# A change to a kernel

A Trainium2 kernel in raw Bass. Each change is traced through the code before it is run; then its result is given, and at the end why.

## The inputs

From the reference program:

~~~python
D_MODEL = 1024
BATCH = 1
SEQ = 512
DEPTH = 1
HEAD_DIM = 64
MIX_WIDTH = D_MODEL
N_GROUPS = 4
GROUP_WIDTH = MIX_WIDTH // N_GROUPS
HEADS_PER_GROUP = GROUP_WIDTH // HEAD_DIM
FOX_HEADS = HEADS_PER_GROUP
MOBA_HEADS = HEADS_PER_GROUP
SB_HEADS = HEADS_PER_GROUP
SWA_HEADS = HEADS_PER_GROUP
SWA_KV_HEADS = SWA_HEADS // 2
SWA_KV_WIDTH = SWA_KV_HEADS * HEAD_DIM
QUERY_BLOCK = 128
MOBA_BLOCK = 256
MOBA_TOPK = 3
MOBA_QUERY_CHUNK = 32
SWA_WINDOW = 128
NUM_BUCKETS = 32
REL_MAX_DISTANCE = 1024
RMS_EPS = 1e-6
FORGET_BIAS_INIT = 2.0
NEG_INF = -1e30
ATTN_SCALE = HEAD_DIM ** -0.5
SPLIT_SIZES = (
    GROUP_WIDTH, GROUP_WIDTH, GROUP_WIDTH, FOX_HEADS, GROUP_WIDTH,
    GROUP_WIDTH, GROUP_WIDTH, GROUP_WIDTH, GROUP_WIDTH,
    GROUP_WIDTH, GROUP_WIDTH, GROUP_WIDTH, GROUP_WIDTH,
    GROUP_WIDTH, SWA_KV_WIDTH, SWA_KV_WIDTH, GROUP_WIDTH,
)
IN_WIDTH = sum(SPLIT_SIZES)
N_NSA_HEADS = 8
N_KV_HEADS = 2
GQA_GROUP = N_NSA_HEADS // N_KV_HEADS
N_BRANCHES = 3
def setup_inputs(seed=0):
    out = dict(first_inputs(seed))
    for name, value in second_inputs(seed + 1).items():
        if name != "x":
            out[name + "_2"] = value
    return out
def setup_inputs(seed=0):
    import zlib
    import numpy as np
    out = dict(_drawn_inputs(seed))
    spreads = {}
    factors = {'norm_gain': 5.256,
     'b_forget': 5.201,
     'fox_qk_gain': 8.0,
     'moba_qk_gain': 8.0,
     'swa_qk_gain': 8.0,
     'sinks': 64.0,
     'rel_bias': 6.99,
     'cmp_pos_k_2': 64.0,
     'gmlp_ln_b_2': 200.0,
     'rel_bias_2': 39.853,
     'norm_mix_pre_2': 8.0,
     'norm_mix_post_2': 21.85,
     'norm_ffn_pre_2': 8.0,
     'norm_ffn_post_2': 25.487,
     'cmp_w1_k_2': 8.0,
     'cmp_w2_k_2': 8.0,
     'cmp_pos_v_2': 8.0,
     'cmp_w1_v_2': 7.229,
     'cmp_w2_v_2': 4.146,
     'gmlp_ln_g_2': 64.0,
     'gmlp_b_s_2': 53.232}
    for name, (base, spread) in spreads.items():
        noise = np.random.default_rng([zlib.crc32(name.encode()), seed]).standard_normal(out[name].shape)
        drawn = base * np.exp(spread * noise) if base else spread * noise
        out[name] = jnp.asarray(drawn.astype(out[name].dtype))
    for name, factor in factors.items():
        out[name] = (out[name] * factor).astype(out[name].dtype)
    return out
~~~

## The kernel

This version passes the check below. Parts that the changes do not touch are left out, as marked.

~~~python
from contextlib import ExitStack
import numpy as np
import concourse.bass as bass
from concourse import mybir
F32 = mybir.dt.float32
F32R = mybir.dt.float32r
BF16 = mybir.dt.bfloat16
ALU = mybir.AluOpType
ACT = mybir.ActivationFunctionType
AX = mybir.AxisListType
P = 128
SEQ = 512
D = 1024
NT = SEQ // P
KD = D // P
HD = 64
EPS = 1e-6
LN_EPS = 1e-5
MASK = -1e30
FLOOR = -1e29
QSCALE = HD ** -0.5
FF = 2816
NCMP = 31
RING = 6
FQ, FV, FG = 0, 512, 772
MQ, MV, MG = 1028, 1540, 1796
SQ_, SV, SG_ = 2052, 2564, 2820
WQ, WG = 3076, 3588
# ... lines 29 to 39 left out
W_OUT = [[(0, 512)], [(512, 512)]]
GU_CHUNKS = FF // 256
DOWN_TILES = FF // P
HALVES = {"out2": (1, 0)}
FULL = [[(3, 0, 4)], [(2, 0, 3), (0, 0, 1)], [(1, 0, 2)]]
BAND = [[(1, 0, 2), (2, 1, 2)], [(3, 2, 2), (0, 0, 1)]]
KEYS = [[0], [1, 3], [2]]
KEY_COLS = {0: 0, 1: 512, 3: 896, 2: 1024}
POS = {3: 0, 2: 1, 0: 2, 1: 3}
def rel_bucket_of(dist, max_distance):
    half = 16
    d = np.maximum(dist, 0)
    ratio = np.log(np.maximum(d, half).astype(np.float32) / np.float32(half)).astype(np.float32)
    large = half + (ratio / np.float32(np.log(max_distance / half)) * np.float32(half)).astype(np.int32)
    return np.where(d < half, d, np.minimum(large, 31))
def one_hot(dist, valid, max_distance):
    out = np.zeros((33, len(dist)), np.float32)
    b = rel_bucket_of(dist, max_distance)
    out[b[valid], np.nonzero(valid)[0]] = 1.0
    out[32, ~valid] = MASK
    return out
# ... lines 61 to 80 left out
    for phase, chunks in (("in1", CHUNKS1), ("out1", W_OUT), ("in2", CHUNKS2), ("out2", W_OUT)):
# ... lines 82 to 88 left out
        for part in range(2):
# ... lines 90 to 97 left out
def halves(phase):
    return HALVES.get(phase, (0, 1))
def k_tile(phase, n):
    return 4 * halves(phase)[n // 4] + n % 4
def make_timeline(first, n_slots):
    tl = []
    def hi_lo(s):
        if s + 4 < n_slots:
            tl.append(("split", s + 4))
    def mm(phase, c, n, per=1):
        for j in range(per):
            hi_lo(first[phase, c] + n * per + j)
        tl.append(("mm", phase, c, n))
# ... lines 111 to 113 left out
    def at(tick, *steps):
        queue[tick] += list(steps)
    def softmax_head(tick, name, h, plan, lag_t=2, lag_o=4):
        for g in range(len(plan)):
            at(tick + g, ("S", name, h, g))
            at(tick + g + lag_t, ("T", name, h, g))
            at(tick + g + lag_o, ("O", name, h, g))
    for name, tick in (("fox", 8), ("moba", 24), ("swa", 48)):
        step = 2 if name == "fox" else 1
# ... lines 123 to 145 left out
    def flush(tick, *product):
        order = lambda x: 0.5 if x[:2] == ("qt", "cmp") else rank[x[0]]
        steps = sorted(queue[tick], key=order)
        tl.extend(x for x in steps if order(x) <= 1)
        if product:
            mm(*product)
            if product[2] == KD - 1:
                tl.append(("ev", *product[:2]))
        tl.extend(x for x in steps if order(x) > 1)
        queue[tick] = []
    def out_product(phase, after, begun):
        hf = halves(phase)[1]
        for c in range(2):
            for n in range(KD):
                if c == 0 and n == begun and after:
                    tl.extend(("gx", phase, t, hf) for t in range(2))
                if c or n >= begun:
                    mm(phase, c, n)
                if c == 0 and 1 <= n < 3:
                    for t in ((0,), (1, 2, 3))[n - 1]:
                        if after and t < 2:
                            tl.append(("gx", phase, t + 2, hf))
                        tl.append(("xt", phase, t, hf))
                if c == 1 and after:
                    if n == 3:
                        tl.extend(("gx", after, t, 0) for t in range(NT))
                    for t in {4: (0,), 5: (1, 2), 6: (3,)}.get(n, ()):
                        tl.append(("xt", after, t, 0))
            if phase == "out1" or c == 0:
                tl.append(("ev", phase, c))
            if phase == "out2" and c == 0:
                tl.extend(("sqa", t) for t in range(NT))
# ... lines 178 to 180 left out
        for hf in range(2):
# ... lines 182 to 198 left out
    for tick in range(64, 80):
        if 68 <= tick < 68 + begun:
            flush(tick, "out1", 0, tick - 68)
        else:
            flush(tick)
        if tick in (64, 65):
            for t in (2 * (tick - 64), 2 * (tick - 64) + 1):
                tl.append(("xt", "out1", t, 0))
    out_product("out1", "in2", begun)
    tl.append(("windows",))
    for t in range(NT):
        at(8 + t, ("qt", "cmp", t))
        at(21 + t, ("qt", "slc", t))
        at(16 + t, ("qt", "q", t))
        at(24 + t, ("qt", "win", t))
    at(13, ("blocks",))
    at(15, ("hidden", 0))
    at(20, ("hidden", 1))
    at(21, ("cmpkv",))
    at(24, ("gates",))
    rank.update({"blocks": 5, "hidden": 6, "cmpkv": 7, "gates": -5, "CS": 3, "CS_b": 1.5, "CT": 1, "CO": 0})
    for i in range(NT):
        at(25 + i, ("CS", i))
        at(26 + i, ("CS_b", i))
        at(27 + i, ("CT", i))
        at(28 + i, ("CO", i))
    for h in range(16):
        softmax_head(29 + 3 * h, "slc" if h < 8 else "win", h % 8, FULL)
    rank.update({"gm_w": 8, "gm_b": 8, "gm_a": 9, "gm": 10})
    at(33, ("gelu", 0))
    at(41, ("gelu", 1))
    rank["gelu"] = 6
    at(48, ("gm_w", 0))
# ... lines 232 to 237 left out
    for c in range(len(CHUNKS2)):
        for k in range(KD):
# ... lines 240 to 242 left out
            if c == 0 and k < 3:
                for t in ((0,), (1,), (2, 3))[k]:
                    tl.append(("xt", "in2", t, 1))
                    if t < 2:
                        tl.append(("gx", "in2", t + 2, 1))
                if k == 2:
                    for t in range(NT):
                        tl.append(("sq", "in2", t))
                    tl.append(("ms", "in2", 0))
                    tl.append(("cmp_bias",))
    begun = 0
    for tick in range(40, 200):
        if tick >= 68 and tick % 4 == 0 and begun < 1 and queue[tick]:
            flush(tick, "out2", 0, begun)
            begun += 1
        else:
            flush(tick)
        if 62 <= tick < 62 + NT:
            tl.append(("xt", "out2", tick - 62, 1))
    out_product("out2", None, begun)
    mix = [[("sq", "mix", t), ("ms", "mix", t)] for t in range(NT)]
    post = [[("post", "mix", t)] for t in range(NT)]
    sq_gu = [[("sq", "gu", t), ("ms", "gu", t)] for t in range(NT)]
    gx_gu = [[("gx", "gu", t, 0), ("gx", "gu", t, 1)] for t in range(NT)]
    for steps in (mix[0], mix[1], post[0], mix[2], mix[3], post[1], sq_gu[0], post[2], sq_gu[1], gx_gu[0], post[3], sq_gu[2]):
        tl.extend(steps)
    for t in range(NT):
        for hf in range(2):
            if t + 1 < NT:
                tl.append(gx_gu[t + 1][hf])
            tl.append(("xt", "gu", t, hf))
        if t == 0:
            tl.extend(sq_gu[3])
    for c in range(GU_CHUNKS):
        for k in range(KD):
            mm("gu", c, k)
        tl.append(("ev", "gu", c))
    for kt in range(2):
        tl.append(("act", kt))
    for kt in range(DOWN_TILES):
        if kt + 2 < DOWN_TILES:
            tl.append(("act", kt + 2))
        mm("down", kt, 0, 2)
    ffn = [[("sq", "ffn", t), ("ms", "ffn", t)] for t in range(NT)]
    post = [[("post", "ffn", t)] for t in range(NT)]
    for steps in (ffn[0], ffn[1], post[0], ffn[2], post[1], ffn[3], post[2], post[3]):
        tl.extend(steps)
    return tl
def hybrid_two_block_kernel(nc, a, c, out):
    groups, first, n_slots = slots_and_groups()
    timeline = make_timeline(first, n_slots)
    nth, seen = {}, {}
    def kind(step):
        k = step[0]
        return {"S": "sc", "Z": "sc", "C": "sc", "CS": "sc", "hidden": "sc", "gm": "sc", "cmpkv": "sc",
                "T": "tr", "F": "tr", "CT": "tr", "qt": "tr", "gm_w": "tr",
                "OS": "o", "O": "o", "CO": "o", "qa": "ms", "gm_a": "ms"}.get(k, k)
    def by_pool(step):
        return step[1] == "in1" and step[3] == 1
    for step in timeline:
        k_ = "gx_pool" if step[0] == "gx" and by_pool(step) else kind(step)
        nth[step] = seen.get(k_, 0)
        seen[k_] = nth[step] + 1
    with ExitStack() as ctx:
        def sem(name):
            return ctx.enter_context(nc.semaphore(name))
        BASE = 16512
        def at(name, kb, shape, dtype=F32):
            return nc.alloc_sbuf_tensor_at(name, [P] + shape, dtype, offset=BASE + int(kb * 1024))
        XT = at("XT", 0, [KD, 2, SEQ], F32R)
        WR = at("WR", 32, [RING, 2, 512], F32R)
        RAW = at("RAW", 56, [2, 4, 512])
        R1 = at("R1", 72, [NT, D])
        R2 = at("R2", 88, [NT, D])
        ident = at("ident_sb", 104, [P])
# ... lines 318 to 327 left out
        prob = at("prob", 124, [2, 1280])
# ... lines 329 to 398 left out
        psum = ctx.enter_context(nc.psum_tensor("psum", [P, 8, 512], F32))
        MM = [psum[:, i, :] for i in range(4)]
        SC = [psum[:, 4, :], psum[:, 5, :]]
        TR = psum[:, 6, :]
        OB = psum[:, 7, :]
        XB = [psum[:, 4 + i, :] for i in range(4)]
        WINDOWS = psum[:, 6:8, :].rearrange("p b n -> p (b n)")
        SET = [[psum[:, i, :] for i in range(4)], [psum[:, 4 + i, :] for i in range(4)]]
        rows_d = nc.dram_tensor("rows_scratch", [20, 640], F32, kind="Internal").ap()
        rep_d = nc.dram_tensor("rep_scratch", [20, P, 640], F32, kind="Internal").ap()
        repb_d = nc.dram_tensor("repb_scratch", [4, P, 384], F32, kind="Internal").ap()
# ... lines 410 to 442 left out
        hot_r = sem("cmp_hots_copied")
# ... lines 444 to 448 left out
        xt_lo = sem("xt_lo")
        qn_done = sem("qk_normed")
        s_cmp = sem("cmp_hots_landed")
        cmp_in = sem("cmp_bias_in_psum")
# ... lines 453 to 455 left out
        tr_in = sem("transposes_in_psum")
        tr_out = sem("transposes_out_of_psum")
        o_in = sem("o_in_psum")
        o_out = sem("o_out_of_psum")
# ... lines 460 to 476 left out
        cs_exp = sem("cmp_exp")
# ... lines 478 to 482 left out
        def group_cols(phase, chunk):
            return {"in1": CHUNKS1, "out1": W_OUT, "in2": CHUNKS2, "out2": W_OUT}[phase][chunk]
        weights = {"in1": a["w_in"], "out1": a["w_out"], "in2": a["w_in_2"], "out2": a["w_out_2"],
                   "gu": a["w_gate_up_2"], "down": a["w_down_2"]}
        def evac_engine(phase, chunk, t):
            if phase == "out1":
                return "dve"
            return "act" if t % 2 == 0 else "dve"
        ev_count = {}
        n_act = n_dve = 0
        for step in timeline:
# ... lines 494 to 503 left out
        def wait_evacuated(eng, step):
            eng.wait_ge(ev_act, ev_count[step][0])
            eng.wait_ge(ev_dve, ev_count[step][1])
        HEADS = {"fox": (FULL, 4), "moba": (FULL, 4), "swa": (BAND, 4), "slc": (FULL, 8), "win": (FULL, 8)}
        def prev_head(name, h):
            if h:
                return (name, h - 1)
            return {"fox": None, "moba": ("fox", 3), "swa": ("sb", 3), "slc": ("cmp", 3), "win": ("slc", 7)}[name]
        def last_o(head):
            name, h = head
            if name == "sb":
                return ("OS", h)
            if name == "cmp":
                return ("CO", h)
            return ("O", name, h, len(HEADS[name][0]) - 1)
        def head_index(name, h):
            return {"fox": 0, "moba": 4, "swa": 12, "slc": 0, "win": 8}[name] + h
        def segments(plan, g):
            col = 0
            n = sum(len(x) for x in plan[:g])
            for i, j, m in plan[g]:
                yield i, j, m, col, n
                col += m * P
                n += 1
        def width(plan, g):
            return P * sum(m for _, _, m in plan[g])
        GROUP_AT = [0, 512, 1024]
        KINDS1 = {"fox": 0, "moba": 1, "sb": 2, "swa": 3}
        def q_of(name, h):
            e = 64 * (h % 2)
            if name in KINDS1:
                return qkT1[e:e + 64, KINDS1[name] % 2, h // 2, :]
            return qS[:, h, :]
        def k_of(name, h, x=0):
            e = 64 * (h % 2)
            if name in KINDS1:
                return qkT1[e:e + 64, KINDS1[name] % 2, 2 + h // 2, :]
            return kS[0 if name == "slc" else 1][:, x, h // 4, :]
        def v_of(name, h, j):
            if name in ("slc", "win"):
                return V2[:, j, 0 if name == "slc" else 1, :], h // 4
            if name == "swa":
                return V1[:, j, 768:896], h // 2
            lo = 256 * KINDS1[name] + P * (h // 2)
            return V1[:, j, lo:lo + P], h % 2
        def bias_of(name, h, i, m):
            if name == "fox":
                return fox_c[:, h, 0:m * P]
            if name == "moba":
                return bias_moba[:, h, 384 - P * i:512]
            if name == "swa":
                return bias_swa[:, h, 256 - m * P:256]
            return bias_t5[:, h, 384 - P * i:512]
        def q_ready(name):
            return {"slc": ("qt", "q", 3), "win": ("qt", "win", 3)}.get(name, ("qt", name, 3))
        high_index = {}
        for step in timeline:
# ... lines 561 to 563 left out
        for step in timeline:
# ... lines 565 to 568 left out
            def copy(o, i):
                if phase == "out2":
                    return eng.activation(o, i, ACT.Copy) if act_ else eng.tensor_copy(o, i)
                r = rr[:, t:t + 1]
                return eng.activation(o, i, ACT.Copy, scale=r) if act_ else eng.tensor_scalar(o, i, r, None, ALU.mult)
# ... lines 574 to 612 left out
        def wait_bank(eng, phase, ch, t):
            if t < NT - 1:
                eng.wait_ge(bank_full, (NT - 1) * order4.index(("mm", phase, ch, KD - 1)) + t + 1)
            else:
                eng.wait_ge(w_used, first[phase, ch] + KD)
        def by_dve(step):
            return step[3] == 1
        def take_transposed(eng, step):
            _, name, h, g = step
            w = width(HEADS[name][0], g)
            eng.wait_ge(tr_in, nth[step] + 1)
            prev = prev_head(name, h)
            if prev is not None:
                same = prev[0] in HEADS and HEADS[prev[0]][0] is HEADS[name][0]
                eng.wait_ge(o_in, nth[("O", *prev, g) if same else last_o(prev)] + 1)
            dst, src = probT[:, GROUP_AT[g]:GROUP_AT[g] + w], TR[:, 0:w]
            (eng.activation(dst, src, ACT.Copy) if eng is nc.scalar else eng.tensor_copy(dst, src)).then_inc(tr_out, 1)
        def xt_bank(step):
            _, phase, t, hf = step
            if (phase, hf) in (("in1", 0), ("in1", 1), ("out1", 0), ("out2", 1)):
                return ("mm", (2 * t + hf) % 4 if phase == "in1" else t)
            return ("xb", (2 * t + hf) % 4 if phase == "gu" else (t % 2 if phase == "in2" else t))
        xt_before, by_bank = {}, {}
        for step in timeline:
            if step[0] == "xt":
                xt_before[step] = by_bank.get(xt_bank(step))
                by_bank[xt_bank(step)] = step
        def wait_rows(eng, phase, hf, count):
            eng.wait_ge(count, nth["xt", phase, 3, hf] + 1)
        o_heads = {}
        n_heads = 0
        for step in timeline:
# ... lines 645 to 647 left out
        o_total1 = o_heads[last_o(("swa", 3))]
        block = ctx.enter_context(nc.Block())
        @block.sync
        def _(sp):
            def bcast(dst, src, n):
                return sp.dma_start(dst, src.rearrange("o n -> o n").broadcast_to([P, n]))
            x_v = a["x"].rearrange("o (t p) d -> p (o t) d", p=P)
            raw_count = [0, 0]
            def load_group(g):
# ... lines 657 to 660 left out
                W = weights[phase]
# ... lines 662 to 674 left out
            def load_tables():
                sp.dma_start(tab1[0:32, :], a["rel_bias"]).then_inc(s_tab, 16)
                sp.dma_start(tab2[0:32, :], a["rel_bias_2"]).then_inc(s_tab, 16)
                for name, lo, n in (("hot_full", 0, 640), ("hot_band", 640, 384), ("hot_t5", 1024, 640)):
                    sp.dma_start(hots[0:33, lo:lo + n], c[name]).then_inc(s_tab, 16)
            def small_loads():
                sp.dma_start(tri_raw[:, 0:512], c["tri_ones"]).then_inc(s_const, 16)
                sp.dma_start(tri_raw[:, 512:640], c["suffix"]).then_inc(s_const, 16)
                sp.dma_start(stage[:, 0:128], c["causal"]).then_inc(s_const, 16)
                sp.dma_start(stage[:, 128:256], c["strict"]).then_inc(s_const, 16)
                with nc.allow_non_contiguous_dma(reason="gains as columns: a few hundred words, once"):
                    for n, name in enumerate(("fox_qk_gain", "moba_qk_gain", "swa_qk_gain")):
                        for e in range(2):
                            sp.dma_start(qk_gain[64 * e:64 * e + 64, 2 * n:2 * n + 2],
                                         a[name].rearrange("o j d -> d (o j)")).then_inc(s_const, 16)
                bcast(b_forget, a["b_forget"], 4).then_inc(s_const, 16)
                bcast(sinks, a["sinks"], 4).then_inc(s_const, 16)
            def store_rows():
                sp.wait_ge(tab_out, 4)
                sp.dma_start(rows_d[0:4, 0:640], rows[0:4, 0:640]).then_inc(s_rows, 16)
                sp.dma_start(rows_d[4:8, 0:384], rows[4:8, 640:1024]).then_inc(s_rows, 16)
                sp.dma_start(rows_d[8:16, 0:640], rows[0:8, 1024:1664]).then_inc(s_rows, 16)
            def replicate_rows():
                sp.wait_ge(s_rows, 48)
                for lo, n in ((0, 4), (8, 8)):
                    for h in range(lo, lo + n):
                        sp.dma_start(rep_d[h], rows_d[h:h + 1, :].broadcast_to([P, 640])).then_inc(s_rep, 16)
                for h in range(4):
                    sp.dma_start(repb_d[h], rows_d[4 + h:5 + h, 0:384].broadcast_to([P, 384])).then_inc(s_rep, 16)
            def skewed(dst, rep, h, n, pitch):
                return sp.dma_start(dst, bass.AP(rep.tensor, h * P * pitch + P - 1, [[pitch - 1, P], [1, n]]))
            def load_bias1():
                sp.wait_ge(s_rep, 16 * 16)
                for h in range(4):
                    skewed(bias_moba[:, h, :], rep_d, h, 512, 640).then_inc(s_bias1, 16)
                for h in range(4):
                    skewed(bias_swa[:, h, :], repb_d, h, 256, 384).then_inc(s_bias1, 16)
            def load_bias2():
                sp.wait_ge(tr_in, nth["F", 3, 2] + 1)
                sp.wait_ge(sp_done, 4)
                for h in range(8):
                    skewed(bias_t5[:, h, :], rep_d, 8 + h, 512, 640).then_inc(s_bias2, 16)
            def load_hot_cmp():
                sp.wait_ge(sc_out, nth["S", "moba", 3, 2] + 1)
                sp.dma_start(hot_cmp[0:33, :], c["hot_cmp"]).then_inc(s_cmp, 16)
            def load_x_again():
                sp.wait_ge(sc_in, nth["S", "swa", 3, 1] + 1)
                sp.dma_start(x_again[:, :, :], x_v).then_inc(s_xa, 16)
            def load_w1(which):
                if which == "k":
                    wait_evacuated(sp, ("ev", "out1", 1))
                else:
                    sp.wait_ge(sc_in, nth["hidden", 0] + 1)
                src = a[f"cmp_w1_{which}_2"]
                sp.dma_start(w1[:, :, :], src.rearrange("o (m p) f -> p (o m) f", p=P)).then_inc(s_w1, 16)
            def load_small2():
                for e in range(2):
                    sp.dma_start(w2k[:, :, 64 * e:64 * e + 64],
                                 a["cmp_w2_k_2"].rearrange("o (f p) d -> p (o f) d", p=P)).then_inc(s_small2, 16)
                sp.dma_start(w2v[:, :, :], a["cmp_w2_v_2"].rearrange("o (f p) d -> p (o f) d", p=P)).then_inc(s_small2, 16)
                with nc.allow_non_contiguous_dma(reason="position rows as columns, once"):
                    for n, name in enumerate(("cmp_pos_k_2", "cmp_pos_v_2")):
                        v = a[name].rearrange("o (m e) d -> e d (o m)", e=2)
                        for e in range(2):
                            sp.dma_start(pos[64 * e:64 * e + 64, 16 * n:16 * n + 16], v[e]).then_inc(s_small2, 16)
                    sp.dma_start(gmlp_b, a["gmlp_b_s_2"].rearrange("o g t -> t (o g)")).then_inc(s_small2, 16)
            def load_gmlp():
                sp.wait_ge(w_used, first["in2", 4] + KD)
                sp.dma_start(ws_nat[:, :, :], a["gmlp_w_s_2"].rearrange("o g t s -> t (o g) s")).then_inc(s_gm_in, 16)
                bcast(ln_g[:, :], a["gmlp_ln_g_2"], 512).then_inc(s_gm_in, 16)
                bcast(ln_b[:, :], a["gmlp_ln_b_2"], 512).then_inc(s_gm_in, 16)
            def load_gain(n, name, pre):
                if pre is not None:
                    sp.wait_ge(pre[0], pre[1])
                bcast(gain[n][:, :], a[name], D).then_inc(s_gain, 16)
# ... lines 750 to 766 left out
            bcast(gain[0][:, :], a["norm_gain"], D).then_inc(s_gain, 16)
            sp.dma_start(ident[:, :], c["ident"]).then_inc(s_ident, 16)
            load_tables()
            for t in range(1, NT):
# ... lines 771 to 784 left out
        def _(pe):
            def product(outp, stationary, moving, start, stop):
                for n, (x, y) in enumerate(((0, 0), (0, 1), (1, 0))):
                    last = pe.matmul(outp, stationary(x), moving(y), start=start and n == 0, stop=stop and n == 2)
                return last
            def distance_rows():
                pe.wait_ge(s_tab, 80)
                pe.wait_ge(setup_dve, 1)
                for n, (bank, table) in enumerate(((SC[0], tab1), (SC[1], tab1), (TR, tab2), (OB, tab2))):
                    lo, hi = (0, 512, 1024, 1536, 1664)[n:n + 2]
                    pe.matmul(bank[0:8, 0:hi - lo], table[0:33, :], hots[0:33, lo:hi], start=True, stop=True).then_inc(tab_done, 1)
            def wait_tr(step):
                if nth[step]:
                    pe.wait_ge(tr_out, nth[step])
                else:
                    pe.wait_ge(tab_out, 3)
            def wait_sc(step):
                if nth[step] >= 2:
                    pe.wait_ge(sc_out, nth[step] - 1)
            for step in timeline:
                what = step[0]
                if what == "rows":
                    distance_rows()
                elif what == "windows":
                    pe.wait_ge(hot_r, 1)
                    pe.wait_ge(tr_out, nth["T", "swa", 3, 1] + 1)
                    pe.wait_ge(o_out, o_total1)
                    pe.wait_ge(xt_lo, nth["xt", "out1", 3, 1] + 1)
                    for u in range(55):
                        at_ = 864 - 16 * u
                        last = pe.matmul(WINDOWS[:, 16 * u:16 * u + 16], hot_parts[0:33, at_:at_ + P], tab_parts[0:33, :],
                                         start=True, stop=True)
                    last.then_inc(cmp_in, 1)
                elif what == "xt":
                    _, phase, t, hf = step
                    kind_, i = xt_bank(step)
                    bank = MM[i] if kind_ == "mm" else XB[i]
                    if xt_before[step]:
                        pe.wait_ge(xt_lo, nth[xt_before[step]] + 1)
                    if t == 0:
                        if phase == "in1":
                            pe.wait_ge(s_ident, 16)
# ... lines 827 to 831 left out
                        elif (phase, hf) == ("out1", 1):
                            pe.wait_ge(tr_out, nth["T", "swa", 3, 1] + 1)
                            pe.wait_ge(sc_out, nth["S", "swa", 3, 1] + 1)
                            pe.wait_ge(o_out, o_total1)
                        elif (phase, hf) == ("out2", 0):
                            pe.wait_ge(tr_out, seen["tr"])
                            pe.wait_ge(sc_out, seen["sc"])
                            pe.wait_ge(o_out, n_heads)
                    if phase == "out2":
                        src = R1[:, t, :]
# ... lines 842 to 848 left out
                elif what == "mm":
                    _, phase, ch, n = step
                    s = first[phase, ch] + n
                    if phase == "down":
# ... lines 853 to 855 left out
                        if ch == 0:
                            wait_evacuated(pe, ("ev", "gu", GU_CHUNKS - 1))
                        order = [(hf, t) for hf in range(2) for t in range(NT)]
                        if ch == DOWN_TILES - 1:
# ... lines 860 to 869 left out
                    if ch == 0 and n % 4 == 0:
                        wait_rows(pe, phase, 1 if phase == "in1" else halves(phase)[n // 4], xt_lo)
                    if phase == "gu" and n == 0:
                        if ch == 0:
# ... lines 874 to 982 left out
                elif what == "Z":
                    _, h, g = step
                    wait_sc(step)
                    if h == 0 and g == 0:
                        pe.wait_ge(tr_out, nth["qt", "sb", 3] + 1)
                    bank = SC[nth[step] % 2]
                    for j in KEYS[g]:
# ... lines 990 to 1009 left out
                elif what == "OS":
                    h = step[1]
                    pe.wait_ge(a_done, 3 * h + 3)
                    pe.wait_ge(o_out, o_heads[step] - 1)
                    if h == 0:
                        wait_evacuated(pe, ("ev", "in1", 3))
# ... lines 1016 to 1043 left out
                elif what == "CS":
                    i = step[1]
                    wait_sc(step)
                    if i == 0:
                        pe.wait_ge(sc_out, nth["cmpkv",] + 1)
                        pe.wait_ge(tr_out, nth["qt", "q", 3] + 1)
                    for h in range(8):
                        last = pe.matmul(SC[nth[step] % 2][:, 64 * h:64 * h + 64], qS[:, h, P * i:P * i + P],
                                         kcS[:, h // 4, :, :].rearrange("p x n -> p (x n)"), start=True, stop=True)
                    last.then_inc(sc_in, 1)
                elif what == "CT":
                    i = step[1]
                    wait_tr(step)
                    pe.wait_ge(cs_exp, i + 1)
                    for g in range(2):
                        last = pe.transpose(TR[:, P * g:P * g + P], prob[:, i % 2, P * g:P * g + P], ident[:, :])
                    last.then_inc(tr_in, 1)
                elif what == "CO":
                    i = step[1]
                    pe.wait_ge(tr_out, nth["CT", i] + 1)
                    pe.wait_ge(o_out, o_heads[step] - 1)
                    for g in range(2):
                        last = pe.matmul(OB[:, 256 * g:256 * g + 256], probT[:, P * g:P * g + P],
                                         vbd[:, g, :, :].rearrange("p r d -> p (r d)"), start=True, stop=True)
                    last.then_inc(o_in, 1)
# ... lines 1069 to 1075 left out
                elif what == "gm":
                    u = step[1]
                    wait_sc(step)
                    pe.wait_ge(gm_n, NT)
                    pe.wait_ge(tr_out, nth["gm_w", 1] + 1)
                    for q in range(2):
                        g = 2 * u + q
# ... lines 1083 to 1086 left out
        def _(act):
            link_n = [0]
            def link(ins):
                link_n[0] += 1
                ins.then_inc(a_chain, 1)
                act.wait_ge(a_chain, link_n[0])
# ... lines 1093 to 1099 left out
            for step in timeline:
# ... lines 1101 to 1171 left out
                elif what == "ev":
# ... lines 1173 to 1188 left out
                    if (phase, ch) == ("in1", 5):
                        act.wait_ge(tr_in, nth["qt", "sb", 3] + 1)
                    if (phase, ch) == ("in1", 6):
                        act.wait_ge(gx_done, nth["gx", "in1", 3, 0] + 1)
                        act.wait_ge(gx_pool, NT)
                    if (phase, ch) == ("in2", 2):
                        act.wait_ge(tr_in, nth["qt", "q", 3] + 1)
                    if (phase, ch) == ("in2", 3):
                        act.wait_ge(sc_in, nth["hidden", 1] + 1)
                        act.wait_ge(sc_out, nth["cmpkv",] + 1)
                    if (phase, ch) == ("out2", 0):
                        act.wait_ge(xt_in, nth["xt", "out2", 3, 0] + 1)
                    for t in range(NT):
                        if evac_engine(phase, ch, t) != "act":
# ... lines 1203 to 1229 left out
                elif what == "F":
                    _, h, g = step
                    act.wait_ge(tr_out, nth[step] + 1)
                    if g == 0:
                        act.wait_ge(o_in, nth[last_o(("sb", h - 1) if h else ("moba", 3))] + 1)
                    lo = GROUP_AT[g]
                    w = sum(SEQ - P * j for j in KEYS[g])
                    act.activation(probT[:, lo:lo + w], prob[:, h % 2, lo:lo + w], ACT.Exp).then_inc(a_done, 1)
                elif what == "T" and not by_dve(step):
                    take_transposed(act, step)
                elif what == "hidden":
                    kv = step[1]
                    act.wait_ge(sc_in, nth[step] + 1)
                    if kv == 0:
                        act.wait_ge(tr_in, nth["qt", "cmp", 3] + 1)
                    act.activation(hidT[:, kv, :, :], SC[nth[step] % 2][:, 0:128].rearrange("p (f n) -> p f n", f=2),
                                   ACT.Gelu_apprx_tanh).then_inc(hid_act, 1)
# ... lines 1247 to 1254 left out
                    for t in range(NT):
                        v = R1[:, t, 512:D] if step[1] else zv[:, t, :]
                        act.activation(v, v, ACT.Gelu_apprx_tanh).then_inc(gelu_done, 1)
                elif what == "gates":
                    wait_evacuated(act, ("ev", "in2", 2))
                    act.activation(g_tmp, g_tmp, ACT.Exp, scale=-1.0).then_inc(gate_e, 1)
                elif what == "CS":
                    i = step[1]
                    act.wait_ge(cs_sub, i + 1)
                    act.activation(prob[:, i % 2, 0:256], prob[:, i % 2, 0:256], ACT.Exp).then_inc(cs_exp, 1)
                elif what == "act":
                    kt = step[1]
                    act.wait_ge(ev_dve, ev_count["ev", "gu", kt // 2][1])
                    if kt == 0:
                        act.wait_ge(w_used, first["gu", GU_CHUNKS - 1] + KD)
                    if kt >= 8:
                        act.wait_ge(w_used, first["down", kt - 8] + 2)
                    act.activation(XT[:, kt % 8, 0, :], actT[:, kt, :], ACT.Copy).then_inc(act_hi, 1)
        @block.vector
        def _(dve):
            link_n = [0]
            def link(ins):
                link_n[0] += 1
                ins.then_inc(v_chain, 1)
                dve.wait_ge(v_chain, link_n[0])
# ... lines 1280 to 1283 left out
            def setup():
                dve.wait_ge(s_const, 16 * 12)
                dve.wait_ge(s_ident, 16)
                dve.tensor_copy(identb[:, :], ident[:, :])
                dve.tensor_copy(causal[:, :], stage[:, 0:128])
                dve.tensor_copy(tri[:, :], tri_raw[:, 0:512])
                dve.tensor_copy(suffix[:, :], tri_raw[:, 512:640])
                dve.tensor_copy(strict[:, :], stage[:, 128:256])
                for n in range(3):
                    last = dve.tensor_scalar(qk_gain[:, 2 * n:2 * n + 1], qk_gain[:, 2 * n:2 * n + 1], QSCALE, None, ALU.mult)
                last.then_inc(setup_dve, 1)
                dve.wait_ge(setup_dve, 3)
            for step in timeline:
# ... lines 1297 to 1304 left out
                if step == ("gx", "in2", 0, 0):
                    dve.wait_ge(s_cmp, 16)
                    dve.wait_ge(sc_in, nth["S", "swa", 3, 1] + 1)
                    dve.tensor_copy(hot_parts[0:33, :], hot_cmp[0:33, :])
                    link(dve.tensor_copy(tab_parts[0:33, 0:8], tab2[0:33, :]))
                    dve.tensor_tensor(tab_parts[0:33, 8:16], tab2[0:33, :], tab_parts[0:33, 0:8].bitcast(F32),
                                      ALU.subtract).then_inc(hot_r, 1)
                if what == "gx" and not by_pool(step):
                    _, phase, t, hf = step
# ... lines 1314 to 1319 left out
                    elif phase == "out1":
                        if t == 0:
                            dve.wait_ge(gate_silu, NT * (hf + 1))
                            last_head = ("O", "moba", 3, 2) if hf == 0 else ("O", "swa", 3, 1)
                            dve.wait_ge(o_out, o_heads[last_head])
                        ins = dve.tensor_tensor(R2[:, t, cols], R2[:, t, cols], R1[:, t, cols], ALU.mult)
                    elif phase == "in2":
                        if t == 0:
                            wait_evacuated(dve, ("ev", "out1", hf))
                            dve.wait_ge(s_gain, 32)
                        ins = dve.tensor_tensor(R1[:, t, cols], R2[:, t, cols], gain[0][:, cols], ALU.mult)
                    else:
                        if hf == 0:
                            dve.wait_ge(r_ready, nth["ms", "gu", t] + 1)
                        if t == 0:
                            dve.wait_ge(s_gain, 64)
# ... lines 1336 to 1408 left out
                elif what == "qa":
                    _, name, t = step
                    wait_evacuated(dve, ("ev", "in1", {"fox": 0, "moba": 2, "swa": 5}[name]))
                    link(dve.tensor_tensor(sq[:, :], qk_nat[:, t, :], qk_nat[:, t, :], ALU.mult))
                    link(dve.tensor_reduce(ms8, sq[:, :].rearrange("p (h d) -> p h d", d=HD), AX.X, ALU.add))
# ... lines 1414 to 1419 left out
                elif what == "qt":
# ... lines 1421 to 1444 left out
                    elif name == "cmp":
                        if t == 0:
                            dve.wait_ge(xt_in, nth["xt", "in2", 3, 1] + 1)
                        src = TR.rearrange("p (v g n) -> p v g n", v=2, g=2)
                        for v in range(2):
# ... lines 1450 to 1452 left out
                    else:
                        dve.wait_ge(high_done, high_index[step])
                        v = kS[0 if name == "slc" else 1][:, :, :, tok]
                        last = dve.tensor_tensor(v[:, 1], TR[:, 0:256].rearrange("p (g n) -> p g n", g=2), v[:, 0].bitcast(F32), ALU.subtract)
                    last.then_inc(tr_out, 1)
                elif what == "logf":
                    wait_evacuated(dve, ("ev", "in1", 1))
                    link(dve.tensor_tensor(lf_u.rearrange("p (t h) -> p t h", h=4), lf_u.rearrange("p (t h) -> p t h", h=4),
                                           b_forget.unsqueeze(1).broadcast_to([P, 4, 4]), ALU.add))
                    dve.scalar_tensor_tensor(out=lf_a, in0=lf_u, scalar=-1.0, in1=lf_u, op0=ALU.mult, op1=ALU.min).then_inc(lf_pre, 1)
                    dve.wait_ge(lf_pre, 1)
                    link(dve.tensor_scalar(lf_u, lf_u, -1.0, 0.0, ALU.mult, ALU.max))
# ... lines 1465 to 1472 left out
                elif what == "S":
                    _, name, h, g = step
                    plan = HEADS[name][0]
                    hi = head_index(name, h)
                    buf = prob[:, hi % 2, GROUP_AT[g]:GROUP_AT[g] + width(plan, g)]
                    sl = 4 * (hi % 4)
                    dve.wait_ge(sc_in, nth[step] + 1)
                    if name == "swa" and h < 2:
                        if g == 0:
                            dve.wait_ge(a_done, 3 * (2 + h) + 3)
                    elif name == "slc" and h < 2:
                        dve.wait_ge(tr_in, nth["CT", 2 + h] + 1)
                    elif name == "fox" and h < 2:
                        dve.wait_ge(sq_done, 4)
                        if h == 0 and g == 0:
                            dve.wait_ge(sc_out, nth["C", 0] + 1)
                    elif name in ("moba", "win") and h < 2:
                        dve.wait_ge(tr_in, nth["T", "fox" if name == "moba" else "slc", HEADS["fox" if name == "moba" else "slc"][1] - 2 + h, g] + 1)
                    else:
                        dve.wait_ge(tr_in, nth["T", name, h - 2, g] + 1)
                    if h == 0 and g == 0 and name in ("moba", "swa"):
# ... lines 1494 to 1512 left out
                elif what == "O":
# ... lines 1514 to 1525 left out
                    for gg in range(len(plan)):
                        for i, j, m, col, n in segments(plan, gg):
# ... lines 1528 to 1533 left out
                            else:
                                lo = 256 * KINDS1[name] + HD * h
                                last = dve.tensor_scalar(R2[:, i, lo:lo + HD], src, f, None, ALU.mult)
                    last.then_inc(o_out, 1)
                elif what == "Z":
                    _, h, g = step
# ... lines 1540 to 1544 left out
                    else:
                        dve.wait_ge(a_done, 3 * (h - 2) + g + 1)
                    dve.tensor_copy(prob[:, h % 2, lo:lo + w], SC[nth[step] % 2][:, 0:w]).then_inc(sc_out, 1)
                elif what == "sp":
                    h = step[1]
# ... lines 1550 to 1552 left out
                    dve.scalar_tensor_tensor(out=soft[:, :], in0=prob[:, h % 2, :], scalar=-1.0, in1=prob[:, h % 2, :],
                                             op0=ALU.mult, op1=ALU.min).then_inc(sp_abs, 1)
                elif what == "sp_b":
                    h = step[1]
# ... lines 1557 to 1563 left out
                elif what == "F":
# ... lines 1565 to 1567 left out
                    dve.wait_ge(tr_in, nth[step] + 1)
                    dve.tensor_tensor(prob[:, h % 2, lo:lo + w], prob[:, h % 2, lo:lo + w], TR[:, 0:w], ALU.subtract).then_inc(tr_out, 1)
                elif what == "OS":
                    h = step[1]
                    dve.wait_ge(o_in, nth[step] + 1)
                    lo = 512 + HD * h
                    e = HD * (h % 2)
                    dve.tensor_copy(R2[:, :, lo:lo + HD], OB.rearrange("p (i d) -> p i d", i=4)[:, :, e:e + HD]).then_inc(o_out, 1)
                elif what == "blocks":
                    dve.wait_ge(tr_out, nth["qt", "cmp", 3] + 1)
                    dve.wait_ge(s_small2, 16 * 8)
                    for v in range(2):
# ... lines 1580 to 1606 left out
                        last = dve.tensor_copy(vbd[32 * r:32 * r + 32, :, r, :], bank[32 * r:32 * r + 32, 64:192].rearrange("p (g d) -> p g d", g=2))
                    last.then_inc(sc_out, 1)
                elif what == "gates":
                    wait_evacuated(dve, ("ev", "in2", 2))
                    dve.wait_ge(gate_e, 1)
                    link(dve.tensor_scalar(g_tmp, g_tmp, 1.0, None, ALU.add))
                    link(dve.reciprocal(gates, g_tmp))
                elif what == "CS":
                    i = step[1]
                    p3 = prob[:, i % 2, 0:256].rearrange("p (h n) -> p h n", h=8)
                    dve.wait_ge(sc_in, nth[step] + 1)
                    if i >= 2:
                        dve.wait_ge(tr_in, nth["CT", i - 2] + 1)
                    else:
                        dve.wait_ge(tr_in, nth["qt", "slc", 3] + 1)
                    parts = SC[nth[step] % 2].rearrange("p (h x n) -> p h x n", h=8, x=2)
                    link(dve.tensor_tensor(p3, parts[:, :, 0, :], cmp_bias[:, i, :, :], ALU.add))
                    dve.tensor_tensor(p3, p3, parts[:, :, 1, :], ALU.add).then_inc(sc_out, 1)
                    dve.wait_ge(sc_out, nth[step] + 1)
                    link(dve.tensor_reduce(cm8, p3, AX.X, ALU.max))
                    link(dve.tensor_scalar(cm8, cm8, FLOOR, None, ALU.max))
                    dve.tensor_tensor(p3, p3, cm8.unsqueeze(2).broadcast_to([P, 8, 32]), ALU.subtract).then_inc(cs_sub, 1)
                elif what == "CS_b":
                    i = step[1]
                    p3 = prob[:, i % 2, 0:256].rearrange("p (h n) -> p h n", h=8)
                    dve.wait_ge(cs_exp, i + 1)
                    link(dve.tensor_reduce(cs8, p3, AX.X, ALU.add))
                    link(dve.tensor_scalar(cs8, cs8, 1e-30, None, ALU.max))
                    link(dve.reciprocal(cs8, cs8))
                    gv = gates.rearrange("p (h b q) -> p h b q", h=8, b=3)[:, :, 0, POS[i]]
                    link(dve.tensor_tensor(cf8[:, 8 * i:8 * i + 8], cs8, gv, ALU.mult))
                elif what == "CT":
                    i = step[1]
                    dve.wait_ge(tr_in, nth[step] + 1)
                    dve.wait_ge(o_in, nth["CO", i - 1] + 1 if i else nth[last_o(("swa", 3))] + 1)
                    dve.tensor_copy(probT[:, 0:256], TR[:, 0:256]).then_inc(tr_out, 1)
                elif what == "CO":
                    i = step[1]
# ... lines 1645 to 1647 left out
                    dve.tensor_tensor(R1[:, i, 0:512].rearrange("p (h d) -> p h d", h=8), OB.rearrange("p (h d) -> p h d", h=8),
                                      cf8[:, 8 * i:8 * i + 8].unsqueeze(2).broadcast_to([P, 8, HD]), ALU.mult).then_inc(o_out, 1)
                elif what == "gm_w":
                    u = step[1]
                    dve.wait_ge(tr_in, nth[step] + 1)
                    dve.tensor_tensor(wsT[:, 4 * u:4 * u + 4, :], TR.rearrange("p (q n) -> p q n", q=4),
                                      tri[:, 0:P].bitcast(F32).unsqueeze(1).broadcast_to([P, 4, P]), ALU.mult).then_inc(tr_out, 1)
                elif what == "gm_a":
                    t = step[1]
# ... lines 1657 to 1684 left out
                elif what == "post":
# ... lines 1686 to 1689 left out
                    if t == 0:
                        if name == "mix":
                            wait_evacuated(dve, ("ev", "out2", 0))
                        dve.wait_ge(s_gain, 64 if name == "mix" else 80)
                    dve.wait_ge(r_ready, nth["ms", name, t] + 1)
                    dve.scalar_tensor_tensor(out=R1[:, t, 0:512], in0=lo_half, scalar=rr[:, t:t + 1], in1=gain[1][:, 0:512],
# ... lines 1696 to 1738 left out
_INS = [
# ... lines 1740 to 1744 left out
def kernel(**inputs):
# ... lines 1746 to 1749 left out
    for name in _INS:
        v = np.ascontiguousarray(inputs[name])
        arrays[f"in_{name}_dram"] = v
        args[name] = nc.dram_tensor(f"in_{name}_dram", v.shape, mybir.dt.from_np(v.dtype), kind="ExternalInput").ap()
    for name, v in constants().items():
        arrays[f"const_{name}_dram"] = v
        consts[name] = nc.dram_tensor(f"const_{name}_dram", v.shape, mybir.dt.from_np(v.dtype), kind="ExternalInput").ap()
    out = nc.dram_tensor("out_0_dram", (1, SEQ, D), F32, kind="ExternalOutput").ap()
# ... lines 1758 to 1761 left out
~~~

## The check

Each version is built for the chip and then run in the instruction-level simulator with its race detector on. The run must end, and the outputs must be finite and agree with the reference within bounds. A version can fail by a data race, a semaphore race, a deadlock, NaN or inf, wrong values, a read of memory that it has not written, or a refusal by the build. The simulator fills memory that was never written with NaN and refuses most reads of bytes that still belong to an earlier tile.

## Change 1, to the kernel above

~~~diff
--- before.py
+++ after.py
@@ -208,7 +208,7 @@
     tl.append(("windows",))
     for t in range(NT):
         at(8 + t, ("qt", "cmp", t))
-        at(21 + t, ("qt", "slc", t))
+        at(21 + t // 2, ("qt", "slc", t))
         at(16 + t, ("qt", "q", t))
         at(24 + t, ("qt", "win", t))
     at(13, ("blocks",))
@@ -218,8 +218,8 @@
     at(24, ("gates",))
     rank.update({"blocks": 5, "hidden": 6, "cmpkv": 7, "gates": -5, "CS": 3, "CS_b": 1.5, "CT": 1, "CO": 0})
     for i in range(NT):
-        at(25 + i, ("CS", i))
-        at(26 + i, ("CS_b", i))
+        at(24 + i, ("CS", i))
+        at(25 + i, ("CS_b", i))
         at(27 + i, ("CT", i))
         at(28 + i, ("CO", i))
     for h in range(16):
~~~

### Trace

1. Hunk by hunk.
   - Hunk 1 puts `("qt", "slc", t)` at ticks 21, 21, 22, 22 instead of 21, 22, 23, 24. It touches bank TR, `tr_in`/`tr_out`, `high_done` and `kS`.
   - Hunk 2 puts `("CS", i)` at ticks 24 to 27 (was 25 to 28) and `("CS_b", i)` at 25 to 28 (was 26 to 29). It touches the SC banks, `sc_in`/`sc_out`, `prob[:, i % 2, 0:256]`, `cm8`, `cs_sub`, `cs_exp`, `cs8` and `cf8`.
   - `CT` stays at 27+i and `CO` at 28+i.

2. slc, two per tick: can the second transpose overwrite TR before it is emptied? `wait_tr` waits `pe.wait_ge(tr_out, nth[step])`, and `nth` is recomputed from the new timeline, so each TR use follows the last release. The low half waits `high_done` at `high_index[step]`, also recomputed. The PE part of `qt` is left out, but slc 0 stays at tick 21, so its source is no younger than before.

3. CS 0 at tick 24: are its inputs there? PE waits `sc_out` for `cmpkv` (tick 21) and `tr_out` for `("qt","q",3)` (tick 19). Both are earlier. DVE waits `tr_in` for `("qt","slc",3)`, now at tick 22. That closes it. Had slc 3 stayed at tick 24, the rank order within the tick would have mattered.

4. gates: `at(24, ("gates",))` has rank -5. `CS_b` 0, its first reader, comes at tick 25, and the DVE chain orders it. `CS_b` i waits `cs_exp >= i + 1`, and its CS is one tick earlier. `cm8` and `cs8` stay on one engine with `link`. These close.

5. prob reuse. DVE at CS i >= 2 does `dve.wait_ge(tr_in, nth["CT", i - 2] + 1)`. Before the change, CS 2 and CT 0 were both at tick 27, with CT rank 1 ahead of CS rank 3. Now CS 2 is at tick 26 and CT 0 at tick 27, so DVE waits for a PE step later in the timeline. That alone is not a cycle, as PE can run ahead. What does PE need to reach CT 0?

6. PE at CT 0 needs `cs_exp >= 1`. ACT gives it after `cs_sub` 1, from DVE's CS 0 at tick 24, which is fine. PE's own CS 2 needs only `sc_out >= nth - 1`, which CS 0 or earlier satisfies. PE also needs `wait_tr`: every earlier "tr" use must be released by DVE's `last.then_inc(tr_out, 1)`. The earlier uses include `("qt","win",t)` at ticks 24, 25, 26 and 27.

7. Three cases for the rank of `qt`, whose definition is left out.
   - Above 3: at tick 26 the order is CS_b 1, CS 2, win 2. DVE stands in CS 2 until CT 0's `tr_in`. PE transposes win 2, then at CT 0 waits for win 2's `tr_out`, which DVE issues only after CS 2. This is a cycle.
   - Below 1: win 2 precedes CS 2, but at tick 27 win 3 precedes CT 0. Its `tr_out` is again behind CS 2 on DVE. This is a cycle.
   - Between 1 and 3 (or tied at 3, since win was queued first and the sort is stable): win 2 is released before CS 2 and win 3 follows CT 0. There is no cycle.

8. Which case? `order = lambda x: 0.5 if x[:2] == ("qt", "cmp") else rank[x[0]]` lifts only the cmp transposes ahead of the product, so an ordinary `qt` ranks behind it, above 1. The new block-two ranks begin with `"blocks": 5`, after CS 3, which leaves a place for `qt` at 4. Moving slc 3 off tick 24 is needed only if `qt` sorts after CS. This points to the first case without proving it.

9. Does that case agree with the passing version? Tick 26 held CS 1 and then win 2. CS 1 waits only slc 3. Tick 27 held CT 0, CS 2, win 3, and CT 0 needed win 2 from tick 26. There was no cycle, so the old timeline works with `qt` after CS.

10. CS 3 at tick 27, waiting for CT 1 at tick 28, has the same shape: win 3 of tick 27 would be behind it. CO 0 at tick 28 waits for CT 0's `tr_out`, which DVE issues at rank 1 of tick 27, before CS 3, so that wait adds nothing. The `mm` of tick 27 comes after CT 0 and cannot block it.

11. Weighing: no data race appears, because every reuse of prob, SC and TR still has its wait. The fault is a cycle: DVE in CS 2 waits for `tr_in` from CT 0, while PE before CT 0 waits for `tr_out` of win 2. It holds on every schedule unless the hidden `qt` rank lies above 1 and no higher than 3. The forecast is a deadlock.

Verdict before the run: it deadlocks (chance of passing: 19 in 100).

### Result

The version deadlocked.

~~~text
DeadlockException: Deadlock detected!
simulate(): machine quiescent with 24 timeline(s) still parked — deadlock:
  core 0 I-259: parked on SemWait { wait: SyncWait { sync_type: semaphore, id: 119, ant_name: Some("w_lo"), wait_mode: sem_ge_imm, wait_value: Some(112), wait_reg: None }, receive_overhead_ns: 0 }
  core 0 I-3005: parked on SemWait { wait: SyncWait { sync_type: semaphore, id: 151, ant_name: Some("transposes_out_of_psum"), wait_mode: sem_ge_imm, wait_value: Some(75), wait_reg: None }, receive_overhead_ns: 12 }
  core 0 I-6692: parked on SemWait { wait: SyncWait { sync_type: semaphore, id: 170, ant_name: Some("cmp_sub"), wait_mode: sem_ge_imm, wait_value: Some(3), wait_reg: None }, receive_overhead_ns: 8 }
  core 0 I-8563: parked on SemWait { wait: SyncWait { sync_type: semaphore, id: 150, ant_name: Some("transposes_in_psum"), wait_mode: sem_ge_imm, wait_value: Some(76), wait_reg: None }, receive_overhead_ns: 7 }
  core 0 I-9661: parked on SemWait { wait: SyncWait { sync_type: semaphore, id: 118, ant_name: Some("w_hi"), wait_mode: sem_ge_imm, wait_value: Some(112), wait_reg: None }, receive_overhead_ns: 35 }
[cut]
~~~

## Trying a fix

Steps 5 to 7, first case, found it. `cmp_sub` at 3 is ACT in CS 2; `transposes_in_psum` at 76 is DVE there, awaiting CT 0; `transposes_out_of_psum` at 75 is PE at CT 0, awaiting win 2. CT must precede CS two later, and CO must follow CT.

~~~diff
--- before.py
+++ after.py
@@ -221,6 +221,6 @@
         at(24 + i, ("CS", i))
         at(25 + i, ("CS_b", i))
-        at(27 + i, ("CT", i))
-        at(28 + i, ("CO", i))
+        at(26 + i, ("CT", i))
+        at(27 + i, ("CO", i))
     for h in range(16):
         softmax_head(29 + 3 * h, "slc" if h < 8 else "win", h % 8, FULL)
~~~

CT 0 returns to the tick of CS 2 and ranks ahead of it, while win 2 likely ranks behind both, so PE needs only win 1's release. CO 0 at tick 27 precedes CT 1, whose DVE part waits for it. All four compressed steps keep their old spacing, and slc 3 still precedes CS 0. The remaining risk is a left-out wait in CO or an ordering that win 0 supplied before CS 0; the counts are recomputed. Chance of passing: 88 in 100.

The patched version passed the check.

The run confirms that CT and CO, each one tick earlier, cure the cycle with both of the change's hunks kept; it was not run on a chip. Given up is the extra tick between CS and CT. Naming win 2 guessed at the left-out `qt` rank, which the pass does not settle. "PE needs only win 1's release" is false: `pe.wait_ge(cs_exp, i + 1)` also holds. "CT must precede CS two later" is too strict: it may follow if PE needs no release behind that CS.

## Why change 1 failed

With two alternating buffers in `prob`, `dve.wait_ge(tr_in, nth["CT", i - 2] + 1)` makes DVE in CS i wait for PE's CT i - 2. On the in-order engines that holds only while no TR release that PE needs before that CT lies behind the CS on DVE. In the passing kernel both sat in one tick, and CT (rank 1) went before CS (rank 3).

A chip would hang too: the hang page of the Trainium skill lists unsatisfiable semaphore waits as a cause, and these waits are in the program itself.

The trace in hindsight. The forecast was right. Steps 5 and 7 decided it.

Step 6 is false where "The earlier uses include" win at ticks "24, 25, 26 and 27": if `qt` ranks above 1, as step 8 holds, win 3 of tick 27 follows CT 0, leaving 24, 25 and 26. Step 7 sorts this out. Step 6 is also false where every earlier "tr" use is released by DVE's `last.then_inc(tr_out, 1)`: ACT releases the `T` steps for which `by_dve` is false, and DVE releases `F` in another line. The release at issue here, of a `win` transpose, is DVE's.

Step 9 is false in "CS 1 waits only slc 3": DVE also has `dve.wait_ge(sc_in, nth[step] + 1)`. The conclusion stands.

Step 8 rested on a left-out line, the rank of `qt`. The failing run excludes the harmless case of step 7. The CS 3 and CT 1 pair of step 10 was never reached; the patched version puts both in tick 27, with CT 1 first.

To carry over. When a change moves a step that waits for a buffer's reader, or that reader, compare their places in the timeline. If the waiting step now comes first, check whether the reader's own engine first needs a release that the waiting engine issues after the waiting step.
